# A change to a kernel

A Trainium2 kernel in Tile. Each change is traced through the code before it is run; then its result is given, and at the end why.

## The inputs

From the reference program:

~~~python
D_MODEL = 1024
BATCH = 1
SEQ = 256
DEPTH = 1
EPS = 1e-6
CHUNK = 128
SSD_INNER = D_MODEL
SSD_HEADDIM = 64
SSD_HEADS = SSD_INNER // SSD_HEADDIM
SSD_GROUPS = 2
SSD_STATE = 128
SSD_CONV = 4
SSD_CONV_DIM = SSD_INNER + 2 * SSD_GROUPS * SSD_STATE
LRU_WIDTH = D_MODEL
LRU_BLOCKS = 4
LRU_BLOCK = LRU_WIDTH // LRU_BLOCKS
LRU_CONV = 4
LRU_C = 8.0
RET_HEADS = 4
RET_QK_DIM = D_MODEL // (2 * RET_HEADS)
RET_V_DIM = D_MODEL // RET_HEADS
RET_WIDTH = RET_HEADS * RET_V_DIM
ROPE_BASE = 10000.0
FFN_DIM = 3 * D_MODEL
FFN_CONV = 3
N_BRANCHES = 3
IN_SPLITS = (SSD_INNER, SSD_CONV_DIM, SSD_HEADS, LRU_WIDTH, LRU_WIDTH,
             RET_HEADS * RET_QK_DIM, RET_HEADS * RET_QK_DIM, RET_WIDTH, RET_WIDTH,
             N_BRANCHES * D_MODEL)
IN_PROJ_DIM = sum(IN_SPLITS)
DEPTH_2 = 2
CTX_LEN = 256
GRID_W = 64
CONV_W = D_MODEL // 4
CONV_K = 31
MLSTM_DH = 64
MLSTM_W = D_MODEL // 4
MLSTM_HEADS = MLSTM_W // MLSTM_DH
MLSTM_CHUNK = 64
DIFF_DH = 64
Q_BLOCK = 128
def setup_inputs(seed=0):
    out = dict(first_inputs(seed))
    for name, value in second_inputs(seed + 1).items():
        if name != "x":
            out[name + "_2"] = value
    return out
def setup_inputs(seed=0):
    import zlib
    import numpy as np
    out = dict(_drawn_inputs(seed))
    spreads = {}
    factors = {'ssd_conv_b': 3.247,
     'ssd_norm': 4.365,
     'lru_b_a': 8.0,
     'lru_b_i': 8.0,
     'norm_ffn': 3.254,
     'ffn_conv_b': 4.229,
     'norm1_g_2': 5.349,
     'norm2_g_2': 4.538,
     'conv_b_2': 7.593,
     'conv_ln_g_2': 8.0,
     'conv_ln_b_2': 8.0,
     'mlstm_norm_g_2': 8.0,
     'diff_norm_g_2': 7.104,
     'final_g_2': 2.966}
    for name, (base, spread) in spreads.items():
        noise = np.random.default_rng([zlib.crc32(name.encode()), seed]).standard_normal(out[name].shape)
        drawn = base * np.exp(spread * noise) if base else spread * noise
        out[name] = jnp.asarray(drawn.astype(out[name].dtype))
    for name, factor in factors.items():
        out[name] = (out[name] * factor).astype(out[name].dtype)
    return out
~~~

## The kernel

This version passes the check below. Parts that the changes do not touch are left out, as marked.

~~~python
import math
from contextlib import ExitStack
import numpy as np
import concourse.bass as bass
import concourse.tile as tile
from concourse import mybir
F32 = mybir.dt.float32
F32R = mybir.dt.float32r
U32 = mybir.dt.uint32
I32 = mybir.dt.int32
F16 = mybir.dt.float16
AF = mybir.ActivationFunctionType
ALU = mybir.AluOpType
AX = mybir.AxisListType
PSUM = bass.MemoryType.PSUM
P = 128
T = 256
D = 1024
EPS = 1e-6
BIG = 1e30
HUGE = 3e38
GSCALE = 32768.0
E0 = (0, 2, 2)
O1, O2, OW = 2, 3, 3
def _cols(v):
    return np.ascontiguousarray(np.asarray(v).reshape(-1, P).T)
def _cm(w):
    k, n = w.shape
    return np.ascontiguousarray(
        w.reshape(k // 1024, 8, P, n // P, P).transpose(3, 0, 2, 1, 4)).reshape(n // P, k // 1024, P, 1024)
def _pad_rows(v):
    o = np.zeros((P, 1), np.float32)
    o[:v.shape[0], 0] = v
    return o
def _params(i):
    items = []
    def add(name, a):
        items.append((name, a))
    add("norm_mix", _cols(i["norm_mix"][0]))
    add("ssd_conv_w", np.concatenate([_cols(i["ssd_conv_w"][0, t]) for t in range(4)], 1))
    add("ssd_conv_b", _cols(i["ssd_conv_b"][0]))
    add("ssd_dt_bias", _pad_rows(i["ssd_dt_bias"][0]))
    add("ssd_a_log", _pad_rows(i["ssd_a_log"][0]))
    add("ssd_d", _cols(np.repeat(i["ssd_d"][0], 64)))
    add("ssd_norm", _cols(i["ssd_norm"][0]))
    add("lru_conv_w", np.concatenate([_cols(i["lru_conv_w"][0, t]) for t in range(4)], 1))
    add("lru_conv_b", _cols(i["lru_conv_b"][0]))
    add("lru_b_a", _cols(i["lru_b_a"][0]))
    add("lru_b_i", _cols(i["lru_b_i"][0]))
    add("lru_lambda", _cols(i["lru_lambda"][0]))
    add("norm_ffn", _cols(i["norm_ffn"][0]))
    add("ffn_conv_w", np.concatenate([_cols(i["ffn_conv_w"][0, t]) for t in range(3)], 1))
    add("ffn_conv_b", _cols(i["ffn_conv_b"][0]))
    add("norm_final", _cols(i["norm_final"]))
    add("final_g", _cols(i["final_g_2"]))
    add("cc", np.stack([_cols(i["c_2"][0]), _cols(i["c_ctx_2"])], 2).reshape(P, 16))
    for l in range(2):
        add(f"ada_b{l}", _cols(i["ada_b_2"][l]))
# ... lines 59 to 68 left out
        add(f"mnorm{l}", _cols(np.tile(i["mlstm_norm_g_2"][l], 2)))
# ... lines 70 to 78 left out
def _consts():
# ... lines 80 to 100 left out
    col = np.tile(np.arange(64), T // 64).astype(f)
    a2 = np.concatenate([row[:, None] * ia, col[:, None] * ia], -1).astype(f)
    ac = np.tile(np.repeat(np.cos(a2).T, 2, 0), (2, 1))
    as_ = np.tile(np.repeat(np.sin(a2).T, 2, 0), (2, 1))
# ... lines 105 to 120 left out
    z, xbc, dt, ly, lx, q, k, v, rg, gp = [w[:, o[j]:o[j + 1]] for j in range(10)]
# ... lines 122 to 160 left out
def build(tc, I, out, off, dbg=None):
    nc = tc.nc
    es = ExitStack()
    V, A, G, PE = nc.vector, nc.scalar, nc.gpsimd, nc.tensor
    def TP(name, bufs=1, **k):
        return tc.tile_pool(name=name, bufs=bufs, **k)
    def dump(name, ap):
        if dbg is not None and name in dbg:
            ap = ap.bitcast(F32) if ap.dtype == F32R else ap
            nc.gpsimd.dma_start(dbg[name], ap)
    perm = es.enter_context(TP("perm"))
    dram = es.enter_context(TP("dramp", 1, space=bass.MemoryType.DRAM))
    def mark(name):
        if dbg is not None and "marks" in dbg:
            dbg["marks"].append((name, nc.get_next_instruction_name()))
    class Banks:
        def __init__(s, stack, name, proj, misc, side=None):
            k = dict(space=PSUM)
            if side:
                k["side"] = side
            s.p = stack.enter_context(TP(name + "p", proj, **k)) if proj else None
            s.m = stack.enter_context(TP(name + "m", misc, **k)) if misc else None
        def proj(s):
            return s.p.tile([P, 512], F32, name="pp")
        def misc(s):
            return s.m.tile([P, 512], F32, name="pm")
    class Ring:
        def __init__(s, pool, n1, n2):
            s.pool, s.n1, s.n2 = pool, n1, n2
        def t1(s, n=T):
            return s.pool.tile([P, T], F32, name="t1", bufs=s.n1)[:, :n]
        def t2(s, n=2 * T):
            return s.pool.tile([P, 2 * T], F32, name="t2", bufs=s.n2)[:, :n]
    xT = perm.tile([P, 8, T], F32, name="xT")
# ... lines 195 to 197 left out
    gen = perm.tile([P, 512], F32, name="gen")
    nc.scalar.dma_start(gen, I["gen"])
    par = perm.tile([P, I["par"].shape[1]], F32, name="par")
    nc.scalar.dma_start(par, I["par"])
    cT = perm.tile([P, 8, T], F32, name="cT")
    nc.gpsimd.dma_start(cT.rearrange("p k t -> p (k t)"), I["ctxT"])
    ident, ones, rperm, iota = [gen[:, j * P:(j + 1) * P] for j in range(4)]
    def pr(name, j=0, n=1):
        o, w = off[name]
        return par[:, o + j:o + j + n]
    def split(hi, lo, src, eng=None):
        A.activation(hi, src, AF.Copy)
        (eng or V).tensor_sub(lo, src, hi.bitcast(F32))
    class Stream:
        def __init__(s, stack, name, raw, hl, pattern, side=None):
            k = dict(side=side) if side else {}
            s.raw = stack.enter_context(TP(name + "r", raw, **k))
            s.hl = stack.enter_context(TP(name + "s", hl, **k))
            s.turn, s.pattern = 0, pattern
        def __call__(s, ap):
            raw = s.raw.tile([P, 1024], F32, name="raw")
            nc.sync.dma_start(raw, ap)
            hi = s.hl.tile([P, 1024], F32R, name="whi")
            lo = s.hl.tile([P, 1024], F32R, name="wlo")
            e = G if s.pattern[s.turn % len(s.pattern)] == "G" else V
            s.turn += 1
            split(hi, lo, raw, e)
            return hi.rearrange("p (k n) -> p k n", k=8), lo.rearrange("p (k n) -> p k n", k=8)
    W = Stream(es, "w", 3, 3, "VVG")
    def regroup(w, k):
        return [z.rearrange("p k n -> p (k n)").rearrange("p (k n) -> p k n", k=k) for z in w]
    class Tiles:
        def __init__(s, parts):
            s.parts = parts
        def __getitem__(s, i):
            return s.parts[i[1]]
    def mm3(ps, w, x, ks=range(8), x0=0, start=True, stop=True):
        wh, wl = w
        xh, xl = x
        ks = list(ks)
        for j, k in enumerate(ks):
            PE.matmul(ps, wh[:, k], xh[:, x0 + k], start=start and j == 0, stop=False)
            PE.matmul(ps, wh[:, k], xl[:, x0 + k], start=False, stop=False)
        for j, k in enumerate(ks):
            PE.matmul(ps, wl[:, k], xh[:, x0 + k], start=False, stop=stop and j == len(ks) - 1)
    def mm3t(ps, x, w, kx, kw, start, stop):
        xh, xl = x
        wh, wl = w
        PE.matmul(ps, xh[:, kx], wh[:, kw], start=start, stop=False)
        PE.matmul(ps, xl[:, kx], wh[:, kw], start=False, stop=False)
        PE.matmul(ps, xh[:, kx], wl[:, kw], start=False, stop=stop)
    def token_major(wt, bk, chunks, kper, h, n):
        pv = [bk.proj(), bk.proj()]
        hh, hl = h
        for c, ap in enumerate(chunks):
            w = regroup(wt(ap), kper)
            for kk in range(kper):
                k = c * kper + kk
                for t in range(2):
                    ts = slice(t * P, (t + 1) * P)
                    mm3t(pv[t][:, :n], (hh[:, :, ts], hl[:, :, ts]), w, k, kk, k == 0, k == 7)
        return pv
    def rsqrt_of(m, r, t):
        V.tensor_single_scalar(r.bitcast(I32), m.bitcast(I32), 1, op=ALU.logical_shift_right)
        V.tensor_scalar(r.bitcast(I32), r.bitcast(I32), -1.0, float(0x5F3759DF), op0=ALU.mult, op1=ALU.add)
        for _ in range(3):
            V.scalar_tensor_tensor(t, r, -0.5, r, op0=ALU.mult, op1=ALU.mult)
            V.tensor_mul(t, t, m)
            V.scalar_tensor_tensor(r, t, 1.5, r, op0=ALU.add, op1=ALU.mult)
    def rstd_cm(rg, bank, x, nk, denom, eps=None):
# ... lines 268 to 274 left out
        q = rg.pool.tile([P, 3, 2], F32, name="rq", bufs=2)
# ... lines 276 to 286 left out
    def norm_split(rg, x, rstd, gcol, shcol, hi, lo):
        for k in range(8):
            h = rg.t1()
            V.scalar_tensor_tensor(h, x[:, k], gcol(k), rstd, op0=ALU.mult, op1=ALU.mult)
            if shcol is None:
                A.activation(hi[:, k], h, AF.Copy)
                V.tensor_sub(lo[:, k], h, hi[:, k].bitcast(F32))
            else:
                A.activation(hi[:, k], h, AF.Identity, bias=shcol(k))
                V.scalar_tensor_tensor(lo[:, k], h, shcol(k), hi[:, k].bitcast(F32),
                                       op0=ALU.add, op1=ALU.subtract)
# ... lines 298 to 311 left out
    def scan_add(o, x, rows, n, initial=0.0):
        V.tensor_tensor_scan(o, ones[:rows, 0:1].to_broadcast([rows, n]), x, initial,
                             op0=ALU.mult, op1=ALU.add)
    C_XBC, C_LX, C_Q, C_K, C_Z, C_LY, C_RG, C_GP = 0, 12, 20, 24, 28, 36, 44, 52
    def conv(ps, dst, j, ntiles, taps, w, b):
        wc = lambda t: w[:, t * ntiles + j:t * ntiles + j + 1]
        A.activation(dst, ps, AF.Identity, scale=wc(taps - 1), bias=b[:, j:j + 1])
        for t in range(taps - 1):
            d = taps - 1 - t
            V.scalar_tensor_tensor(dst[:, d:], ps[:, :T - d], wc(t), dst[:, d:], op0=ALU.mult, op1=ALU.add)
    def first_mix(side_work):
        fs = ExitStack()
        bk = Banks(fs, "fa", 4, 3)
        chunk = W
        rg = Ring(fs.enter_context(TP("fsm")), 14, 3)
        bp = fs.enter_context(TP("fb8", 8))
        def b8(dt=F32):
            return bp.tile([P, 8, T], dt, name="b8")
        hs_ = ExitStack()
        hp = hs_.enter_context(TP("fh"))
        hh = hp.tile([P, 8, T], F32R, name="fhh")
        hl = hp.tile([P, 8, T], F32R, name="fhl")
# ... lines 334 to 336 left out
        mrg = hp.tile([P, 8, T], F32, name="mrg")
        def proj(n):
            ps = bk.proj()[:, :T]
            mm3(ps, chunk(I["w1"][n]), h)
            return ps
        def twice_silu(ps):
            th = rg.t1()
            A.activation(th, ps, AF.Tanh, scale=0.5)
            V.scalar_tensor_tensor(th, th, 1.0, ps, op0=ALU.add, op1=ALU.mult)
            return th
        def branch(bi, yh, yl):
            for n in range(8):
                pg = proj(C_GP + bi * 8 + n)
                tg = rg.t1()
                A.activation(tg, pg, AF.Tanh, scale=0.5)
                ps = bk.proj()[:, :T]
                mm3(ps, chunk(I["wb"][bi * 8 + n]), (yh, yl))
                if bi == 0:
                    V.scalar_tensor_tensor(mrg[:, n], tg, 1.0, ps, op0=ALU.add, op1=ALU.mult)
                else:
                    V.scalar_tensor_tensor(tg, tg, 1.0, ps, op0=ALU.add, op1=ALU.mult)
                    V.tensor_add(mrg[:, n], mrg[:, n], tg)
# ... lines 359 to 361 left out
        tri = sp.tile([P, P], F32, name="tri")
        nc.scalar.dma_start(tri, I["tri"])
        wdt = sp.tile([P, P], F32, name="wdt")
        nc.scalar.dma_start(wdt, I["wdt"])
        wdh = sp.tile([P, 8, 16], F32R, name="wdh")
        wdl = sp.tile([P, 8, 16], F32R, name="wdl")
        split(wdh.rearrange("p k n -> p (k n)"), wdl.rearrange("p k n -> p (k n)"), wdt)
        cw = sp.tile([P, 48], F32, name="cw")
        cb_ = sp.tile([P, 12], F32, name="cb_")
# ... lines 371 to 373 left out
        bc = sp.tile([P, 4, T], F32, name="bc")
# ... lines 375 to 379 left out
        rows = sp.tile([P, 3, T], F32, name="rows")
# ... lines 381 to 383 left out
        na = sp.tile([P, 1], F32, name="na")[:16]
# ... lines 385 to 389 left out
        tok = sp.tile([P, 5, 16], F32, name="tok")
# ... lines 391 to 407 left out
        cbT = sp.tile([P, 2, 2, P], F32, name="cbT")
# ... lines 409 to 413 left out
        bmt = sp.tile([P, 2, P], F32, name="bmt")
# ... lines 415 to 427 left out
        S = sp.tile([P, 1024], F32, name="S")
# ... lines 429 to 469 left out
        sl = sp.tile([P, 8], F32, name="sl")
        V.tensor_scalar(sl, pr("lru_lambda", 0, 8), -1.0, None, op0=ALU.mult)
        lp = log1p_exp_neg_abs(rg, sl, 8, P)
        hc = sp.tile([P, 8], F32, name="hc")
        V.scalar_tensor_tensor(hc, sl, 0.0, lp, op0=ALU.max, op1=ALU.add)
        nhc = sp.tile([P, 8], F32, name="nhc")
        V.tensor_scalar(nhc, hc, 4.0, None, op0=ALU.mult)
        V.tensor_scalar(hc, hc, -4.0, None, op0=ALU.mult)
        hb = sp.tile([P, 16], F32, name="hb")
# ... lines 479 to 485 left out
        at, et = b8(), b8()
# ... lines 487 to 523 left out
        rt = sp.tile([P, 1540], F32, name="rt")
# ... lines 525 to 547 left out
        scr = sp.tile([P, 4, 2, P], F32, name="scr")
# ... lines 549 to 556 left out
        ktd = sp.tile([P, 4, P], F32, name="ktd")
# ... lines 558 to 561 left out
        kv = sp.tile([P, 4, T], F32, name="kv")
        qd = sp.tile([P, 4, P], F32, name="qd")
# ... lines 564 to 613 left out
        hs_.close()
        fs.close()
    def ffn(pieces, start, more, rate):
        mark("fb ffn")
        fs = ExitStack()
        bk = Banks(fs, "ff", 2, 1)
        rg = Ring(fs.enter_context(TP("ffs")), 4, 0)
        bp = fs.enter_context(TP("ff8"))
        fh, fl = [bp.tile([P, 8, T], F32R, name=n) for n in ("fh", "fl")]
        norm_split(rg, xT, rstd_cm(rg, bk.misc, xT, 8, D), lambda k: pr("norm_ffn", k), None, fh, fl)
        at = [0, 0, 0.0]
        def proj():
            at[1] += 1
            return (more if at[0] >= start and at[1] % 2 else bk).proj()[:, :T]
        def step():
            at[0] += 1
            if at[0] > start:
                at[2] += rate
                while at[2] >= 1:
                    at[2] -= 1
                    next(pieces, None)
                    mark("fb ffn")
        hid = {}
        def hidden(c, q):
# ... lines 638 to 647 left out
            hid[c, q] = [bp.tile([P, T], F32R, name=n, bufs=8 + AH) for n in ("ah", "al")]
            split(*hid[c, q], y)
            step()
        def back(c, n, ks=range(8), ps=None, w=None):
            x = [Tiles([hid[c, q][j] if (c, q) in hid else None for q in range(8)]) for j in range(2)]
            first = ps is None
            if first:
                ps, w = proj(), W(I["wf2"][n, c])
            mm3(ps, w, x, ks, start=first, stop=ks[-1] == 7)
            if ks[-1] == 7:
                V.tensor_add(xT[:, n], xT[:, n], ps)
            step()
            return ps, w
        AH = 1
# ... lines 662 to 678 left out
        dump("x1", xT)
        fs.close()
    modT = [perm.tile([P, 48, 2], F32, name=f"mod{l}") for l in range(2)]
    gsc = [perm.tile([P, 2, 2, 8], F32, name=f"gsc{l}") for l in range(2)]
    scb = perm.tile([P, 8, 2], F32, name="scb")
    def ada_silu():
        t = perm.tile([P, 16], F32, name="adat")
        A.activation(t, pr("cc", 0, 16), AF.Tanh, scale=0.5)
        V.scalar_tensor_tensor(t, t, 1.0, pr("cc", 0, 16), op0=ALU.add, op1=ALU.mult)
        V.tensor_scalar(scb.rearrange("p k s -> p (k s)"), t, 0.5, None, op0=ALU.mult)
    def ada(l, adaw, bk, rounds=(0, 1, 2)):
        mark(f"ada{l}")
        adar = adaw.tile([P, 512], F32, name="adar", bufs=1)
        G.memset(adar, 0.0)
        for r in rounds:
            ps = bk.proj()
            for k in range(8):
                for hf in range(2):
                    w = adaw.tile([P, 1024], F32, name="aw")
# ... lines 698 to 718 left out
    def sh_col(l, nm, s):
        return lambda k: modT[l][:, 24 * nm + k, s:s + 1]
    def gate_col(l, nm, s, k):
        return modT[l][:, 24 * nm + 16 + k, s:s + 1]
    def sc_col(l, nm, s):
        return lambda k: gsc[l][:, nm, s, k:k + 1]
    X = (xT, cT)
    class Keep:
        def __init__(s, pool):
            s.dk = pool.tile([P, 4, T], F32, name="kdk")
            s.dv = pool.tile([P, 2, 512], F32, name="kdv")
            s.C = pool.tile([P, 2, 2, 130], F32, name="kC")
            s.sl = pool.tile([P, 2, 4, P], F32, name="ksl")
            s.mp = pool.tile([P, 1], F32, name="kmp")
    N_MK, N_DK, N_CA, N_MQ, N_MO, N_DQ = 0, 2, 6, 10, 12, 14
    class Mix:
        def __init__(m, l, s, keep, pool, w, bk, bkd, gpool=None):
            m.l, m.s, m.keep, m.lat, m.pool, m.W, m.bk, m.bkd = l, s, keep, s == 0, pool, w, bk, bkd
            m.nm = f"m{l}{s}"
            m.gpool = gpool or pool
            m.sp = pool(m.nm)
            m.rg = Ring(pool(m.nm + "r"), 6, 3)
            msk = m.sp.tile([P, T], F32, name="msk")
            nc.sync.dma_start(msk, I["sec"][:, 2 * T:])
            m.msk = msk.rearrange("p (d t) -> p d t", d=2)
            if m.lat:
                cs = m.sp.tile([P, 2 * T], F32, name="cs")
                nc.sync.dma_start(cs, I["sec"][:, :2 * T])
                m.cos, m.sin = cs[:, :T], cs[:, T:]
        def proj(m, n):
            ps = m.bk.proj()[:, :T]
            mm3(ps, m.W(I["w2"][m.l, n]), m.h)
            return ps
        def pair(m):
            return (m.sp.tile([P, 8, T], F32R, name="pairh"), m.sp.tile([P, 8, T], F32R, name="pairl"))
        def norm(m):
            mark(m.nm + " norm")
            l, s, rg = m.l, m.s, m.rg
            m.h = m.pair()
            norm_split(rg, X[s], rstd_cm(rg, m.bk.misc, X[s], 8, D), sc_col(l, 0, s), sh_col(l, 0, s), *m.h)
        def gate_weights(m):
            wg = m.sg.tile([P, 800], F32, name="wg")
            nc.sync.dma_start(wg, I["w2g"][m.l])
            w = [m.sg.tile([P, 8, 100], F32R, name=n) for n in ("wgh", "wgl")]
            split(*[z.rearrange("p k n -> p (k n)") for z in w], wg)
            return w
        def gates(m, w=None):
            mark(m.nm + " gates")
            l, s, rg, lat, keep, sp, bk = m.l, m.s, m.rg, m.lat, m.keep, m.sp, m.bk
            m.qb = sp.tile([P, T], F32, name="qb")
            m.tk = sp.tile([P, 2, 2, P], F32, name="tk")
            m.gx = ExitStack()
            sg = m.sg = m.gpool(m.nm + "g", m.gx)
            if lat:
                rg = Ring(sg, 4, 0)
            m.gw = w or m.gate_weights()
            pg = bk.misc()[:100, :T]
            mm3(pg, m.gw, m.h)
            gi = sg.tile([P, T], F32, name="gi")[:36]
            gf = sg.tile([P, T], F32, name="gf")[:36]
            G.memset(gi, 0.0)
            G.memset(gf, 0.0)
            gb = pr(f"gate_b{l}")
            V.tensor_scalar(gi[0:4], pg[0:4], gb[0:4], None, op0=ALU.add)
            V.tensor_scalar(gi[32:36], pg[32:36][:, ::-1], gb[32:36], None, op0=ALU.add)
            A.activation(gf[0:4], pg[64:68], AF.Identity, bias=gb[64:68])
            A.activation(gf[32:36], pg[96:100][:, ::-1], AF.Identity, bias=gb[96:100])
            lf = log1p_exp_neg_abs(rg, gf, T, 36)
            V.scalar_tensor_tensor(lf, gf, 0.0, lf, op0=ALU.min, op1=ALU.subtract)
            b = sg.tile([P, T], F32, name="mb")[:36]
            scan_add(b, lf, 36, T)
            cc = gi
            V.tensor_sub(cc, gi, b)
            M = sg.tile([P, T], F32, name="mM")[:36]
            m.gv = b, cc, M, gf
        def gates2(m):
            mark(m.nm + " gates2")
            keep, lat, sg = m.keep, m.lat, m.sg
            b, cc, M, fl = m.gv
            V.tensor_tensor_scan(M, cc, cc, keep.mp[:36] if lat else 0.0, op0=ALU.max, op1=ALU.max)
            qa = sg.tile([P, T], F32, name="qa")
            G.memset(qa, 0.0)
            G.memset(m.qb, 0.0)
            w = sg.tile([P, T], F32, name="mw")[:36]
            if lat:
                A.activation(w, M, AF.Exp, scale=-1.0, bias=keep.mp[:36])
            else:
                nM = sg.tile([P, 1], F32, name="nM")[:36]
                V.tensor_scalar(nM, M[:, T - 1:], -1.0, None, op0=ALU.mult)
                A.activation(w, cc, AF.Exp, bias=nM)
                V.tensor_add(keep.mp[:36], b[:, T - 1:], M[:, T - 1:])
            V.tensor_add(fl, b, M)
            A.activation(fl, fl, AF.Exp, scale=-1.0)
# ... lines 812 to 819 left out
        def rope(m, ps, emit):
            xx, sn = m.rg.t1(), m.rg.t1()
            A.activation(xx, ps, AF.Copy)
            p2 = m.bk.misc()[:, :T]
            PE.matmul(p2, rperm, xx, start=True, stop=True)
            V.tensor_mul(sn, p2, m.sin)
            G.tensor_mul(xx, xx, m.cos)
            emit(xx, sn)
        def mkv(m):
            mark(m.nm + " mkv")
            m.sb = m.pool(m.nm + "b")
            l, s, rg, lat, keep, sp, bk = m.l, m.s, m.rg, m.lat, m.keep, m.sb, m.bk
            m.kc = sp.tile([P, 2, T], F32, name="kc")
            for n in range(2):
                ps = m.proj(N_MK + n)
                A.activation(m.kc[:, n], ps, AF.Copy, scale=0.125)
            m.vx = sp.tile([P, 2, 324], F32, name="vx")
# ... lines 837 to 841 left out
        def state(m):
            rg, keep, sp, bk = m.rg, m.keep, m.sb, m.bk
            kt = sp.tile([P, 2, T], F32, name="kt")
            for t in range(2):
# ... lines 846 to 848 left out
                A.activation(kt[:, t], pt[:, :T], AF.Copy)
            G.memset(keep.C, 0.0)
            for d in range(2):
                kw = rg.t2().rearrange("p (t h e) -> p t h e", t=2, h=4)
# ... lines 853 to 855 left out
                for pp in range(2):
# ... lines 857 to 860 left out
                    for e in range(2):
                        V.tensor_copy(keep.C[64 * e:64 * e + 64, pp, d, 65 * e:65 * e + 65],
                                      ps[64 * e:64 * e + 64, 65 * e:65 * e + 65])
        def dkv(m, sp=None):
            mark(m.nm + " dkv")
            l, lat, keep = m.l, m.lat, m.keep
            m.dk = keep.dk if not lat else m.sp.tile([P, 4, T], F32, name="dk")
            m.dv = keep.dv if not lat else m.sp.tile([P, 2, 512], F32, name="dv")
            for n in range(4):
                ps = m.proj(N_DK + n)
                if lat:
                    m.rope(ps, lambda xx, sn: V.tensor_add(m.dk[:, n], xx, sn))
                else:
                    A.activation(m.dk[:, n], ps, AF.Copy)
            pv = token_major(m.W, m.bk, [I["w2dv"][l, c] for c in range(4)], 2, m.h, 512)
            for t in range(2):
                A.activation(m.dv[:, t], pv[t], AF.Copy)
        def dqp(m):
            mark(m.nm + " dq")
            m.dq = m.sp.tile([P, 4, 2, T], F32, name="dq")
            G.memset(m.dq, 0.0)
            for hd in range(4):
                ps = m.proj(N_DQ + hd)
                if m.lat:
                    def emit(xx, sn):
                        V.tensor_add(xx, xx, sn)
                        for j in range(2):
                            r = slice(64 * j, 64 * j + 64)
                            A.activation(m.dq[r, hd, j], xx[r], AF.Copy, scale=0.125)
# ... lines 890 to 894 left out
        def mq(m):
            mark(m.nm + " mq")
            sp = m.sb
            m.qc = sp.tile([P, 2, T], F32, name="qc")
            m.qz = sp.tile([P, 4, T], F32, name="qz")
            G.memset(m.qz, 0.0)
            for n in range(2):
                ps = m.proj(N_MQ + n)
                A.activation(m.qc[:, n], ps, AF.Copy)
                for e in range(2):
                    V.tensor_copy(m.qz[64 * e:64 * e + 64, 2 * n + e], m.qc[64 * e:64 * e + 64, n])
        def rest(m):
            mark(m.nm + " rest")
            rg, sp = m.rg, m.sb
            m.u = sp.tile([P, 2, T + 30], F32, name="cu")
# ... lines 910 to 918 left out
            m.to = sp.tile([P, 2, T], F32, name="to")
# ... lines 920 to 923 left out
        def conv(m):
            mark(m.nm + " conv")
            l, rg, sp, u, bk = m.l, m.rg, m.sb, m.u, m.bk
            y = sp.tile([P, 2, T], F32, name="cy")
            for n in range(2):
                cw = lambda t: pr(f"conv_w{l}", 2 * t + n)
                y2 = sp.tile([P, T], F32, name="cy2")
                A.activation(y[:, n], u[:, n, 0:T], AF.Identity, scale=cw(0), bias=pr(f"conv_b{l}", n))
                A.activation(y2, u[:, n, 1:1 + T], AF.Copy, scale=cw(1))
                for t in range(2, 31):
                    if t % 4 == 0:
                        V.scalar_tensor_tensor(y[:, n], u[:, n, t:t + T], cw(t), y[:, n], op0=ALU.mult, op1=ALU.add)
                    else:
                        tmp = sp.tile([P, T], F32, name="cx", bufs=3)
# ... lines 938 to 955 left out
        def mlstm(m):
            mark(m.nm + " mlstm")
            l, s, rg, lat, keep, sp, tk, vx, bk = m.l, m.s, m.rg, m.lat, m.keep, m.sb, m.tk, m.vx, m.bk
            if lat:
                inter = sp.tile([P, 2, 2, 260], F32, name="inter")
                for t in range(2):
                    for pp in range(2):
                        ps = bk.misc()
                        PE.matmul(ps[:, :260], m.qc[:, pp, t * P:(t + 1) * P],
                                  keep.C[:, pp].rearrange("p d e -> p (d e)"), start=True, stop=True)
                        for d in range(2):
                            for e in range(2):
# ... lines 968 to 971 left out
            St = sp.tile([P, 4, 2, T], F32, name="St")
# ... lines 973 to 978 left out
            hsum = sp.tile([P, 2, 4, 64], F32, name="hsum")
            yield
            for d in range(2):
                for t in range(2):
# ... lines 983 to 1003 left out
                    src = pn.rearrange("p (h e) -> p h e", h=4)[:, :, :65]
                    if lat:
                        V.tensor_add(nd, src, inter[:, t, d].rearrange("p (h e) -> p h e", h=4))
                    else:
                        A.activation(nd, src, AF.Copy)
                    dn = sp.tile([P, 4], F32, name="dn", bufs=2)
# ... lines 1010 to 1015 left out
                        V.tensor_mul(hsum[:, t], nd[:, :, :64], db)
                    else:
                        t2 = rg.t1().rearrange("p (h e) -> p h e", h=4)
                        V.tensor_mul(t2, nd[:, :, :64], db)
                        V.tensor_add(hsum[:, t], hsum[:, t], t2)
                    if (d, t) != (1, 1):
                        yield
                        mark(m.nm + " mlstm")
            hf = hsum.rearrange("p t h e -> p (t h) e")
            sq = rg.t2().rearrange("p (a e) -> p a e", e=64)
            V.tensor_mul(sq, hf, hf)
            sc = sp.tile([P, 4, 8], F32, name="hms")
            V.tensor_reduce(sc[:, 0], sq, axis=AX.X, op=ALU.add)
            V.tensor_scalar(sc[:, 0], sc[:, 0], 1.0 / 64, EPS, op0=ALU.mult, op1=ALU.add)
            rs = sc[:, 1]
            rsqrt_of(sc[:, 0], rs, sc[:, 2])
            V.tensor_mul(hf, hf, rs[:, :, None].to_broadcast([P, 8, 64]))
            hg = sp.tile([P, 1], F32, name="hg")
            V.tensor_scalar(hg, pr(f"mnorm{l}"), 0.5, None, op0=ALU.mult)
            for n in range(2):
                ps = bk.misc()[:, :T]
                for t in range(2):
                    PE.transpose(ps[:, t * P:(t + 1) * P],
                                 hsum[:, t, 2 * n:2 * n + 2].rearrange("p h e -> p (h e)"), ident)
                V.scalar_tensor_tensor(m.to[:, n], m.to[:, n], 1.0, ps, op0=ALU.add, op1=ALU.mult)
                V.tensor_scalar(m.to[:, n], m.to[:, n], hg, None, op0=ALU.mult)
                split(m.mx[0][:, 2 + n], m.mx[1][:, 2 + n], m.to[:, n])
            dump(f"mlstm{l}{s}", m.to)
        def diff(m):
            mark(m.nm + " diff")
            l, s, lat, keep, sp, bk = m.l, m.s, m.lat, m.keep, m.sb, m.bkd
            segs = ([(keep.dk, keep.dv)] if lat else []) + [(m.dk, m.dv)]
            nk = T * len(segs)
            nj = nk // P
            dp = m.pool(m.nm + "d")
            rg = Ring(dp, 6 if lat else 4, 0)
            lam_init = 0.8 - 0.6 * math.exp(-0.3 * l)
            sc = sp.tile([P, 8], F32, name="dsc")
            lo_, _ = off[f"lamp{l}"]
            lv = par[:, lo_:lo_ + 4].rearrange("p (a b) -> p a b", a=2)
            V.tensor_mul(sc[:, 0:2], lv[:, :, 0], lv[:, :, 1])
            ps = bk.misc()
            PE.matmul(ps[:, :2], ones, sc[:, 0:2], start=True, stop=True)
            A.activation(sc[:, 2:4], ps[:, :2], AF.Exp)
            nlam, dg = sc[:, 4:5], sc[:, 5:6]
            V.tensor_sub(nlam, sc[:, 3:4], sc[:, 2:3])
            V.tensor_scalar(nlam, nlam, -lam_init, None, op0=ALU.add)
            V.tensor_scalar(dg, pr(f"dnorm{l}"), 1.0 - lam_init, None, op0=ALU.mult)
            ep = sp.tile([P, 4, 2], F32, name="dep")
            E, PT = {}, {}
            def scores(hd, t):
                rc = dp.tile([P, 8], F32, name="rc", bufs=3)
                E[hd, t] = [rc]
                for j in range(2):
                    pscore = bk.misc()
                    for g, (kk, _) in enumerate(segs):
                        PE.matmul(pscore[:, g * T:(g + 1) * T], m.dq[:, hd, j, t * P:(t + 1) * P], kk[:, hd],
                                  start=True, stop=True)
                    V.tensor_reduce(rc[:, j:j + 1], pscore[:, :nk], axis=AX.X, op=ALU.max, negate=True)
                    e = dp.tile([P, nk], F32, name="E", bufs=4)
                    A.activation(e, pscore[:, :nk], AF.Exp, bias=rc[:, j:j + 1], accum_out=rc[:, 2 + j:3 + j])
                    E[hd, t].append(e)
            def combine(hd, t):
                rc, e1, e2 = E.pop((hd, t))
                if t == 0:
                    PT[hd] = dp.tile([P, nj, T], F32, name="pT", bufs=2 if lat else 1)
                V.reciprocal(rc[:, 4:5], rc[:, 3:4])
                V.scalar_tensor_tensor(rc[:, 5:6], rc[:, 4:5], nlam, rc[:, 2:3], op0=ALU.mult, op1=ALU.mult)
                V.scalar_tensor_tensor(e1, e2, rc[:, 5:6], e1, op0=ALU.mult, op1=ALU.add)
                V.scalar_tensor_tensor(ep[:, hd, t:t + 1], rc[:, 2:3], EPS, rc[:, 2:3], op0=ALU.mult, op1=ALU.mult)
                pt = m.bk.proj()
                for j in range(nj):
                    PE.transpose(pt[:, j * P:(j + 1) * P], e1[:, j * P:(j + 1) * P], ident)
                A.activation(PT[hd][:, :, t * P:(t + 1) * P], pt[:, :nk].rearrange("p (j q) -> p j q", q=P), AF.Copy)
            def out(hd):
                ps = m.bk.proj()[:, :T]
                for j in range(nj):
                    vv = segs[j // 2][1]
                    PE.matmul(ps, vv[:, j % 2, hd * P:(hd + 1) * P], PT[hd][:, j], start=j == 0, stop=j == nj - 1)
                o = rg.t1()
                A.activation(o, ps, AF.Copy)
                rs = rstd_cm(rg, m.bk.proj, o[:, None], 1, 128, ep[:, hd])
                V.scalar_tensor_tensor(o, o, dg, rs, op0=ALU.mult, op1=ALU.mult)
                split(m.mx[0][:, 4 + hd], m.mx[1][:, 4 + hd], o)
            units = [(hd, t) for hd in range(4) for t in range(2)]
            scores(*units[0])
            for n, u in enumerate(units):
# ... lines 1103 to 1105 left out
                if u[1] == 1:
                    out(u[0])
                yield
                mark(m.nm + " diff")
        def core(m):
            d, r = m.diff(), m.mlstm()
            next(r, None)
            for n, _ in enumerate(d):
                if n % 2:
                    next(r, None)
            for _ in r:
                pass
        def wout(m):
            mark(m.nm + " wout")
            x = X[m.s]
            dump(f"mix{m.l}{m.s}", m.mx[0])
            for n in range(8):
                ps = m.bk.proj()[:, :T]
                mm3(ps, m.W(I["wo2"][m.l, n]), m.mx, ks=(2, 3, 4, 5, 6, 7, 0, 1))
                V.scalar_tensor_tensor(x[:, n], ps, gate_col(m.l, 0, m.s, n), x[:, n], op0=ALU.mult, op1=ALU.add)
            dump(f"xm{m.l}{m.s}", x)
    def choose(l, q, t, sl, sm, score, bk):
        st = sm.tile([P, 8, 2, 16], F32, name="st")
        iu = sm.tile([P, 8, 2, 16], U32, name="iu")
        bs = sm.tile([P, 8, 16], F32, name="bs")
        bp = sm.tile([P, 8, 16], U32, name="bp")
        tr = sm.tile([P, 3, P], F32, name="tr", bufs=1)
        HG = 2
        def indices(h0):
            hs = slice(h0, h0 + HG)
            sh = [P, HG, 16, 16]
            itf = sm.tile([P, HG, 2, 16], F32, name="itf")
            V.tensor_copy(itf, iu[:, hs])
            pi = sm.tile([P, 2, HG, 16], U32, name="pi")
            V.tensor_single_scalar(pi[:, 0], bp[:, hs], 4, op=ALU.logical_shift_right)
            V.tensor_single_scalar(pi[:, 1], bp[:, hs], 2, op=ALU.logical_shift_right)
            pf = sm.tile([P, 2, HG, 16], F32, name="pf")
# ... lines 1143 to 1148 left out
            for hf in range(2):
                oh = sm.tile(sh, F32, name="oh")
# ... lines 1151 to 1153 left out
                V.tensor_reduce(tr[:, hf, 16 * h0:16 * (h0 + HG)].rearrange("p (h k) -> p h k", h=HG), oh,
                                axis=AX.X, op=ALU.add)
                yield
        for hd in range(8):
            key = sm.tile([P, T], F32, name="key")
# ... lines 1159 to 1161 left out
            s1 = sm.tile([P, 2, P], F32, name="s1")
            A.activation(s1.rearrange("p a n -> p (a n)"), ps[:, :T], AF.Copy)
            s2 = sm.tile([P, 2, P], F32, name="s2")
            for hf in range(2):
# ... lines 1166 to 1169 left out
                V.max_index(iu[:, hd, hf, 8:16], st[:, hd, hf, 8:16], s2[:, hf])
            yield
            cf = sm.tile([P, 112], F32, name="cd")
            G.tensor_add(cf[:, :64].rearrange("p (a b) -> p a b", a=4),
# ... lines 1174 to 1178 left out
            c2 = sm.tile([P, 112], F32, name="c2")
# ... lines 1180 to 1183 left out
            V.max_index(bp[:, hd, 8:16], bs[:, hd, 8:16], c2)
            yield
            if hd % HG == HG - 1:
                yield from indices(hd + 1 - HG)
        g = tr[:, 2].rearrange("p (h k) -> p h k", h=8)
        V.tensor_sub(g, bs, bs[:, :, 0:1].to_broadcast([P, 8, 16]))
        A.activation(g, g, AF.Exp)
        gs = sm.tile([P, 8], F32, name="gs")
        V.tensor_reduce(gs, g, axis=AX.X, op=ALU.add)
        V.reciprocal(gs, gs)
        V.tensor_mul(g, g, gs[:, :, None].to_broadcast([P, 8, 16]))
        yield
        pt = bk.misc()
        for j in range(3):
            PE.transpose(pt[:, j * P:(j + 1) * P], tr[:, j], ident)
        A.activation(sl[:, :2].rearrange("p j t -> p (j t)"), pt[:, :2 * P], AF.Copy)
        hi = sm.tile([P, P], F16, name="ghi")
# ... lines 1201 to 1203 left out
    def spread(sl, Ad, t, sm, bank, share):
        for tg in range(8):
            stg = sm.tile([P, P, 16], F32, name="stg")
            for q4 in range(4):
# ... lines 1208 to 1211 left out
                o2 = sm.tile([P, 4, P], F16, name="o2", bufs=O2)
# ... lines 1213 to 1217 left out
                o1 = sm.tile([P, 4, P], F16, name="o1", bufs=O1)
                V.tensor_tensor(o1, iota[:, None].to_broadcast([P, 4, P]),
                                sl[:, 0, t0:t0 + 4][:, :, None].to_broadcast([P, 4, P]), op=ALU.is_equal)
                ow = sm.tile([P, 4, 2, P], F16, name="ow", bufs=OW)
# ... lines 1222 to 1236 left out
                if q4 == 3:
                    nc.sync.dma_start(Ad[t * 8 + tg], stg.rearrange("p n t -> p (n t)"))
                yield
    def queries(l, w, bk, sp, h):
        n = h[0].shape[-1]
        q = sp.tile([P, 8, n], F32, name="pq", bufs=1)
        for hd in range(8):
            ps = bk.proj()[:, :n]
            mm3(ps, w(I["wq"][l, hd]), h)
            A.activation(q[:, hd], ps, AF.Copy)
        return q
    class ChooseEarly:
        def __init__(m, l, s, w, bk, pool, sls):
            m.l, m.s, m.w, m.bk, m.sls = l, s, w, bk, sls
            m.pool = pool
        def queries(m):
            mark(f"norm2e{m.l}")
            l, s, bk = m.l, m.s, m.bk
            m.sp = m.pool(f"re{l}")
            m.sm = m.pool(f"rm{l}")
            h = (m.sp.tile([P, 8, T], F32R, name="eh", bufs=1), m.sp.tile([P, 8, T], F32R, name="el", bufs=1))
            rg = Ring(m.sp, 6, 0)
            norm_split(rg, X[s], rstd_cm(rg, bk.misc, X[s], 8, D), sc_col(l, 1, s), sh_col(l, 1, s), *h)
            m.q = queries(l, m.w, bk, m.sp, h)
        def choose(m):
            for t in range(2):
                mark(f"choose{m.l}{m.s}")
                for _ in choose(m.l, m.q, t, m.sls[t], m.sm, m.bk.proj, m.bk):
                    yield
                    mark(f"choose{m.l}{m.s}")
    def peer(l, streams, ahead, nproj, kept=0, bo=None, done={}, early=None, side_work=None):
        ns = len(streams)
        N = T * ns
        xs = ExitStack()
        hp = xs.enter_context(TP(f"H{l}"))
        Hh = hp.tile([P, 8, N], F32R, name="Hh")
        Hl = hp.tile([P, 8, N], F32R, name="Hl")
        gp = xs.enter_context(TP(f"pg{l}", 4))
        Ads = [done[s] if s in done else dram.tile([16, P, 2048], F32, name=f"A{l}{s}") for s in streams]
        GX = dram.tile([ahead * 8 - kept, P, N], F32, name=f"GX{l}")
        gk = xs.enter_context(TP(f"pk{l}", kept, side="right")) if kept else None
        mark(f"norm2{l}")
        bk, bks = Banks(xs, f"pe{l}", nproj, 1), Banks(xs, f"ps{l}", 1, 0)
        with TP(f"n2{l}") as sm:
            rg = Ring(sm, 8, 0)
            for j, s in sorted(enumerate(streams), key=lambda x: x[1] not in done):
                norm_split(rg, X[s], rstd_cm(rg, bk.misc, X[s], 8, D), sc_col(l, 1, s), sh_col(l, 1, s),
                           Hh[:, :, j * T:(j + 1) * T], Hl[:, :, j * T:(j + 1) * T])
        Y, At, GT = {}, {}, {}
        def first(g, j, pool=gp):
            ps = bk.proj()[:, :N]
            mm3(ps, W(I["pu"][l, g * 8 + j]), (Hh, Hl))
            gt = pool.tile([P, N], F32, name="gt")
            A.activation(gt, ps, AF.Gelu)
            return gt
        with ExitStack() as ls:
            sp, sm, so = [ls.enter_context(TP(f"{n}{l}", 2)) for n in ("rt", "rs", "rz")]
            (j, s), = [(j, s) for j, s in enumerate(streams) if s not in done]
            W.pattern = "G"
            q = queries(l, W, bk, sp, [z[:, :, j * T:(j + 1) * T] for z in (Hh, Hl)])
            sls = [sp.tile([P, 4, P], F32, name="sl") for t in range(2)]
            bo = bo or Banks(ls, f"po{l}", 0, 2)
            def pieces():
                for t in range(2):
                    mark(f"choose{l}{s}")
                    for _ in choose(l, q, t, sls[t], sm, bks.proj, bk):
                        yield (0.9, 2.0)[1 - l]
                        mark(f"choose{l}{s}")
                for w, it in early or ():
                    mark(f"early{l}")
                    for _ in it:
                        yield w
                        mark(f"early{l}")
                for t in range(2):
                    mark(f"spread{l}{s}")
                    for _ in spread(sls[t], Ads[j], t, so, bo.misc, lambda n: (0, 2, ns)):
                        yield (1.3, 3.0)[1 - l]
                        mark(f"spread{l}{s}")
            if side_work:
                side_work(ls)
            run, credit = pieces(), 0.0
            W.pattern = "G" if ns > 1 else "GV"
            for g in range(ahead):
                for i in range(8):
                    mark(f"ahead{l}")
                    n = g * 8 + i
                    if n < kept:
                        GT[n] = first(g, i, gk)
                    else:
                        nc.sync.dma_start(GX[n - kept], first(g, i))
                    credit += 1
                    while credit > 0 and run:
                        w = next(run, None)
                        if w is None:
                            run = None
                            break
                        credit -= 1 / w
            for _ in run or ():
                pass
        mark(f"peer{l}")
        W.pattern = "VVG"
        yp = xs.enter_context(TP(f"py{l}", 10))
        ap_ = xs.enter_context(TP(f"pa{l}", 2))
        def ustage(g, j):
            if j == 0:
                At[g] = ap_.tile([P, 16 * ns, 8, 16], F32, name="At")
# ... lines 1343 to 1348 left out
            elif g < ahead:
                gt = gp.tile([P, N], F32, name="gt")
# ... lines 1351 to 1355 left out
            yh = yp.tile([P, N], F32R, name="yh")
            yl = yp.tile([P, N], F32R, name="yl")
# ... lines 1358 to 1385 left out
    stages = dbg["stages"] if dbg is not None else 9
    ada_silu()
    with ExitStack() as fs:
        aw = fs.enter_context(TP("adaw0", 3))
        ax = Banks(fs, "ad0", 1, 0)
        first_mix(lambda: ada(0, aw, ax))
    keep = Keep(es.enter_context(TP("keep")))
    if stages >= 1:
        A01 = dram.tile([16, P, 2048], F32, name="A01")
        sls = [keep.sl[:, t] for t in range(2)]
        with ExitStack() as fr:
            w2 = Stream(fr, "w2", 2, 1, "VVG", side="right")
            with ExitStack() as fs:
                bk = Banks(fs, "c0", 2, 3, side="right")
                pool = lambda n, st=fs: st.enter_context(TP(n, side="right"))
                c = Mix(0, 1, keep, pool, w2, bk, bk)
                c.norm()
                c.gates()
                c.dkv()
                c.dqp()
                c.gates2()
                c.gx.close()
                c.mkv()
                c.state()
                c.mq()
                c.rest()
                c.core()
                c.conv()
                c.wout()
            with ExitStack() as fs:
                pool = lambda n: fs.enter_context(TP(n, 2, side="right"))
                bk, more = Banks(fs, "e0", 2, 1, side="right"), Banks(fs, "ffx", 2, 0, side="right")
                e = ChooseEarly(0, 1, w2, bk, pool, sls)
                W.pattern = "VGG"
                e.queries()
                ffn(e.choose(), 20, more, 1)
                W.pattern = "VVG"
    if stages >= 2:
        with ExitStack() as fr:
            right = lambda n, st=fr: st.enter_context(TP(n, side="right"))
            so, ax = right("sp01"), Banks(fr, "sp01", 0, 2, side="right")
            with ExitStack() as fs:
                pool = lambda n, st=fs: st.enter_context(TP(n))
                a = Mix(0, 0, keep, pool, W, Banks(fs, "a0", 2, 2), Banks(fs, "d0", 0, 2), right)
                a.norm()
                a.gates()
                a.dkv()
                a.dqp()
                a.mkv()
                a.mq()
                a.rest()
                a.gates2()
                a.gx.close()
                a.core()
                a.conv()
                a.wout()
            early = [(100 if t == 0 else 3, spread(sls[t], A01, t, so, ax.misc, lambda n, t=t: E0)) for t in range(2)]
            def side(st):
                ada(1, st.enter_context(TP("adaw1", 2)), Banks(st, "ad1", 1, 0), (0,))
            if stages >= 3:
                peer(0, (0, 1), 8, 3, 0, ax, {1: A01}, early, side)
    if stages >= 4:
        with ExitStack() as fs:
            pool = lambda n, st=fs: st.enter_context(TP(n))
            right = lambda n, st: st.enter_context(TP(n, side="right"))
            bk, bd = Banks(fs, "a1", 2, 3), Banks(fs, "d1", 0, 2)
            aw, ax = fs.enter_context(TP("adaw2", 2, side="right")), Banks(fs, "ad2", 1, 0)
            a = Mix(1, 0, keep, pool, W, bk, bd, right)
            with ExitStack() as fc:
                c = Mix(1, 1, keep, lambda n, st=fc: right(n, st), W, bk, bd)
                c.norm()
                a.norm()
                c.gates()
                a.gates(c.gw)
                c.dkv()
                a.dkv()
                c.gates2()
                a.gates2()
                a.gx.close()
# ... lines 1465 to 1476 left out
        mark("final")
        with ExitStack() as fs:
            bk = Banks(fs, "fin", 0, 1)
            rg = Ring(fs.enter_context(TP("fin")), 8, 0)
            rs = rstd_cm(rg, bk.misc, xT, 8, D)
            for n in range(8):
# ... lines 1483 to 1486 left out
def kernel(**inputs):
# ... lines 1488 to 1491 left out
    I = {n: nc.dram_tensor(n, a.shape, mybir.dt.from_np(a.dtype), kind="ExternalInput").ap()
         for n, a in arrays.items()}
    out = nc.dram_tensor("out", (P, 8 * T), F32, kind="ExternalOutput").ap()
# ... lines 1495 to 1500 left out
~~~

## The check

Each version is built for the chip and then run in the instruction-level simulator with its race detector on. The run must end, and the outputs must be finite and agree with the reference within bounds. A version can fail by a data race, a semaphore race, a deadlock, NaN or inf, wrong values, a read of memory that it has not written, or a refusal by the build. The simulator fills memory that was never written with NaN and refuses most reads of bytes that still belong to an earlier tile. Tile gives a tile its slot at its first write; tiles of one tag take their slots in the order in which the code first writes them, while other ready work may be reordered; a deadlock over slots is found when the kernel is built. The race detector takes semaphore waits and drains, with what follows from them, as order. Queue order serves between TensorE's matmuls and transposes, except in the row-tile case below; on another engine it does not order a compute instruction's write after an earlier compute instruction's read, whatever the distance. It also counts as data races, when nothing orders them, two engines on one PSUM bank and 32-partition quadrant, reads included; two matmuls from different row tiles of one tiling mode into one bank and quadrant; and two Pool instructions in which different Q7 cores both read or both write the same 16 partitions, the cores being counted from each operand's start partition. A wait on an engine's compute instruction covers its earlier compute instructions. Most reads of SBUF or PSUM bytes last written under another tensor's name are refused, padding included.

## Change 1, to the kernel above

~~~diff
--- before.py
+++ after.py
@@ -1048,7 +1048,7 @@
             nk = T * len(segs)
             nj = nk // P
             dp = m.pool(m.nm + "d")
-            rg = Ring(dp, 6 if lat else 4, 0)
+            rg = Ring(dp, 6 if lat else 3, 0)
             lam_init = 0.8 - 0.6 * math.exp(-0.3 * l)
             sc = sp.tile([P, 8], F32, name="dsc")
             lo_, _ = off[f"lamp{l}"]
@@ -1300,7 +1300,7 @@
                 for t in range(2):
                     mark(f"choose{l}{s}")
                     for _ in choose(l, q, t, sls[t], sm, bks.proj, bk):
-                        yield (0.9, 2.0)[1 - l]
+                        yield (1.0, 2.0)[1 - l]
                         mark(f"choose{l}{s}")
                 for w, it in early or ():
                     mark(f"early{l}")
@@ -1426,7 +1426,7 @@
             so, ax = right("sp01"), Banks(fr, "sp01", 0, 2, side="right")
             with ExitStack() as fs:
                 pool = lambda n, st=fs: st.enter_context(TP(n))
-                a = Mix(0, 0, keep, pool, W, Banks(fs, "a0", 2, 2), Banks(fs, "d0", 0, 2), right)
+                a = Mix(0, 0, keep, pool, W, Banks(fs, "a0", 1, 2), Banks(fs, "d0", 0, 3), right)
                 a.norm()
                 a.gates()
                 a.dkv()
~~~

### Trace

1. The hunks, in order.
 - Hunk 1, `diff`: the `t1` ring in pool `m.nm + "d"` goes from 4 to 3 slots of [P, 256] F32 when `lat` is false. This concerns Mix(0,1).
 - Hunk 2, `peer`: the weight yielded per `choose` step becomes 1.0 instead of 0.9 for l=1. No buffer is touched.
 - Hunk 3, stage 2: for `Mix(0, 0, ...)`, pool `a0p` (tag `pp`) goes from 2 banks to 1, and `d0m` (tag `pm`) from 2 to 3. `a0m` stays at 2.

2. Hunk 2. `(1.0, 2.0)[1 - l]` gives 1.0 at l=1 and 2.0 at l=0. The consumer does `credit -= 1 / w`. With `credit += 1` per trip, a choose step now costs 1.0 rather than about 1.11, so one step is taken per `first`. Could this skip work? `for _ in run or (): pass` drains whatever is left. Only the interleaving changes, and no tile count depends on it.

3. Hunk 1. In `out(hd)`, `o = rg.t1()` is live until `split(...)`, and `rstd_cm(rg, m.bk.proj, o[:, None], 1, 128, ep[:, hd])` draws more from the same ring. Its body is partly left out, so the number of `t1` tiles it holds at once is not visible. If it holds two beside `o`, three slots suffice; the printed lines do not decide it. Space only shrinks, by 1 KiB per partition.

4. Hunk 3, bank total. Before: a0p 2 + a0m 2 + d0m 2 + sp01 2 = 8. After: 1 + 2 + 3 + 2 = 8. PSUM has 8 banks of 2 KiB per partition, and each `[P, 512]` F32 tile is one bank, so the pools still fit.

5. Hunk 3, users of `bk.proj()`. `m.proj(n)` opens one tile, runs `mm3`, and returns it to be read by `A.activation`; one slot only serialises this. In `rope`, `p2 = m.bk.misc()` belongs to the other pool. In `diff`, `pt` is copied out before `ps` is first written, and `ps` is read into `o` before `rstd_cm` takes its bank. One tile at a time closes these printed places.

6. Who holds two? `token_major` begins `pv = [bk.proj(), bk.proj()]`. `dkv` calls it with `m.bk`: `token_major(m.W, m.bk, [I["w2dv"][l, c] for c in range(4)], 2, m.h, 512)`. For `a` at stage 2, `m.bk` is the a0 Banks, now with one `pp` slot. The other callers of `dkv` print `Banks(fs, "c0", 2, 3, ...)` and `Banks(fs, "a1", 2, 3)`, which keep two.

7. By hand, c=0, kk=0, k=0. At t=0, `mm3t(pv[0][:, :512], ...)` makes the first write of pv[0], which takes the only slot. At t=1, the first write of pv[1] needs a slot of the same tag, so it needs pv[0] released. Release comes after all accesses of pv[0]: its matmuls through k=7 and `A.activation(m.dv[:, t], pv[t], AF.Copy)` at t=0, which stands after the whole loop.

8. Can the scheduler escape by running all pv[0] matmuls first, as ready work? Those for c=0, 1, 2 need three pairs `whi`/`wlo`, and `W = Stream(es, "w", 3, 3, "VVG")` has three slots per tag. At c=3, `W(ap)` allocates a fourth `whi`. Its slot comes from chunk 0 at the earliest, but chunk 0's weights are also read by `mm3t(pv[1]..., w, 0, 0, ...)` and by kk=1, t=1. Those wait for pv[1]'s slot.

9. The cycle is closed. pv[1]'s first write waits for pv[0]'s release; that waits for pv[0]'s k=6 and k=7 matmuls; those wait for chunk 3's `whi`; that waits for chunk 0's release; that waits for pv[1]'s matmuls. Even the most generous reordering cannot break it, because four chunks meet three weight slots. The extra bank in `d0m` serves tag `pm` of another pool and gives `pp` nothing.

10. Weighing. Hunk 2 is harmless and hunk 1 undecided on the printed lines, though a shortage there would also be a slot deadlock. Hunk 3's cycle holds on every schedule and is reached at `a.dkv()` of stage 2. The bank sum fits, so lack of space should not preempt it. The forecast is a deadlock over slots, found when the kernel is built.

Verdict before the run: it deadlocks (chance of passing: 2 in 100).

### Result

The version deadlocked.

~~~text
DeadlockException: Deadlock detected!
Tile whi_11155 (needed by I-11157, InstActivation from kernel.py::209) is waiting for a slot of tag 'whi' (without tag= or offset=, a tile's tag is its name) of pool 'ws' (bufs=3); all of that tag's slots are held by whi_11101, whi_11119, whi_11137.
Tile pp_11098 (needed by I-11108, InstMatmult from kernel.py::246) is waiting for a slot of tag 'pp' (without tag= or offset=, a tile's tag is its name) of pool 'a0p' (bufs=1); all of that tag's slots are held by pp_11097.
Tile raw_11258 (needed by I-11259, InstDMACopy from kernel.py::219) is waiting for a slot of tag 'raw' (without tag= or offset=, a tile's tag is its name) of pool 'wr' (bufs=3); all of that tag's slots are held by raw_11153, raw_11176, raw_11217.
Tile aw_28035 (needed by I-28036, InstDMACopy from kernel.py::698) is waiting for a slot of tag 'aw' (without tag= or offset=, a tile's tag is its name) of pool 'adaw2' (bufs=2); all of that tag's slots are held by aw_28027, aw_28031.
If the tiles on a line above must be live at the same time, raise bufs= for their tag or give some of them another tag.
  line 1495, in kernel: with tile.TileContext(nc) as tc:
~~~

## Trying a fix

Steps 6 to 9 found it: `pp_11098` is `pv[1]`, waiting on `pp_11097`, while `whi_11155` waits on three chunks. The repair must supply a second accumulator; `bk.misc()` in `token_major` does so for every caller and keeps the moved bank.

~~~diff
--- before.py
+++ after.py
@@ -248,5 +248,5 @@
         PE.matmul(ps, xh[:, kx], wl[:, kw], start=False, stop=stop)
     def token_major(wt, bk, chunks, kper, h, n):
-        pv = [bk.proj(), bk.proj()]
+        pv = [bk.proj(), bk.misc()]
         hh, hl = h
         for c, ap in enumerate(chunks):
~~~

The two accumulators now have different tags, so pv[1] can start beside pv[0] and each weight chunk can be released. No bank is added. Rope's earlier `pm` tiles finish without it, and a0m's two slots leave one free. The risk is a left-out line, perhaps in `rest`, that holds two `m.proj` results at once; the printed gating code empties the first before the second, so a pass is more likely. Chance of passing: 70 in 100.

The patched version deadlocked.

~~~text
DeadlockException: Deadlock detected!
Tile pp_11577 (needed by I-11584, InstMatmult from kernel.py::239) is waiting for a slot of tag 'pp' (without tag= or offset=, a tile's tag is its name) of pool 'a0p' (bufs=1); all of that tag's slots are held by pp_11546.
Tile whi_11682 (needed by I-11684, InstActivation from kernel.py::209) is waiting for a slot of tag 'whi' (without tag= or offset=, a tile's tag is its name) of pool 'ws' (bufs=3); all of that tag's slots are held by whi_11580, whi_11615, whi_11646.
Tile raw_12561 (needed by I-12562, InstDMACopy from kernel.py::219) is waiting for a slot of tag 'raw' (without tag= or offset=, a tile's tag is its name) of pool 'wr' (bufs=3); all of that tag's slots are held by raw_11680, raw_11712, raw_12529.
[cut]
~~~

### A second try, on top of the first

The first fault is gone and another that it hid shows: line 239 is now waiting, the first matmul of `mm3`. `pp_11577` needs the one `a0p` slot, held by `pp_11546`. The difference of 31 fits one `mm3` call: two tiles' `pp`/`raw`, a DMA, `whi`, `wlo`, two split instructions and 24 matmuls, so nothing reads the first result between. Two `m.proj` results are likely held together in left-out lines of `rest`; 11615 to 11646 is again 31. `whi_11682` then waits behind the stalled matmuls. The setting line is still `Banks(fs, "a0", 1, 2)`. A repair must give `m.proj` two slots. The change's own three `d0m` banks, which serve `diff` only later, can do so for this Mix alone; the other Mix objects keep their two `pp` banks.

~~~diff
--- before.py
+++ after.py
@@ -736,4 +736,5 @@
             m.l, m.s, m.keep, m.lat, m.pool, m.W, m.bk, m.bkd = l, s, keep, s == 0, pool, w, bk, bkd
             m.nm = f"m{l}{s}"
+            m.acc = bk.proj
             m.gpool = gpool or pool
             m.sp = pool(m.nm)
@@ -747,5 +748,5 @@
                 m.cos, m.sin = cs[:, :T], cs[:, T:]
         def proj(m, n):
-            ps = m.bk.proj()[:, :T]
+            ps = m.acc()[:, :T]
             mm3(ps, m.W(I["w2"][m.l, n]), m.h)
             return ps
@@ -1428,4 +1429,5 @@
                 pool = lambda n, st=fs: st.enter_context(TP(n))
                 a = Mix(0, 0, keep, pool, W, Banks(fs, "a0", 1, 2), Banks(fs, "d0", 0, 3), right)
+                a.acc = a.bkd.misc
                 a.norm()
                 a.gates()
~~~

Two held projections now take two of the three `d0m` slots, so their matmuls run and release the weights. The bank total stays 8. `diff` comes after all projections in the code, so its scores find released slots. The printed users left on `a0p` hold one tile at a time. The remaining risk is a left-out line that holds two `pp` tiles from `bk.proj` directly, which seems less likely than a pass. Chance of passing: 85 in 100.

The patched version passed the check.

The run confirms that `m.proj` on `d0m` builds and, in the simulator, gives right values; the patched version was not run on a chip. The patch cures both slot rings and keeps the three hunks, which no run tested one by one. It gives up some freedom: `d0m` carries these projections before `diff`, and every `token_major` caller takes a `pm` bank. That the held pair is in `rest` stays a guess at left-out lines. The two sentences in the tries that say what a repair must supply are too strict: by the rule, a fourth weight slot could let the first accumulator of `token_major` finish, and copying a held projection to SBUF before the next one would free its slot; neither was run.

## Why change 1 failed

The rule comes from the message: a tile waits until a slot of its tag is free. Two tiles of one tag that the code keeps open together therefore need two slots, unless the first can finish and be read before the second is written. In `token_major` each weight chunk feeds both accumulators, and three weight slots cannot carry four chunks to the end of the first.

The second fault follows the same rule without the weights' help: a result that is read only together with the next projection's keeps its slot while that projection waits for one. Before the change the two `pp` slots of `a0p` protected both places.

On a chip. The build stops while the instructions are being ordered, so no program exists and nothing reaches a chip.

The trace in hindsight. The forecast was right and reached the first cause; steps 6 to 9 decided it. The bank sum in step 4 recounts to 8 before and after. Step 5 covers only the printed users of `bk.proj()`, and the first try's run showed what that leaves open: two results of `m.proj` held at once, likely in left-out lines. Step 3 rested on left-out lines of `rstd_cm`; the patched version keeps three `t1` slots and passed, so they suffice there. Step 2's claim that only interleaving changes follows from the drain loop, and the patched version keeps that hunk too.

To carry over. When banks are moved between PSUM pools with the total unchanged, count for each tag the tiles that any caller keeps open at once, results held across two calls included, and check whether the weight ring has enough slots to finish the first accumulator before the second starts.
